# A change to a kernel

A Trainium2 kernel in Tile for eight cores. Each change is traced through the code before it is run; then its result is given, and at the end why.

## The inputs

From the reference program:

~~~python
D_MODEL = 1024
BATCH = 1
SEQ = 1024
DEPTH = 1
N_META = 16
ATTN_WIDTH = D_MODEL // 2
SSM_WIDTH = D_MODEL - ATTN_WIDTH
N_ATTN_HEADS = 4
QK_DIM = ATTN_WIDTH // N_ATTN_HEADS // 2
V_DIM = 2 * QK_DIM
ROT_DIM = QK_DIM // 4
ROPE_THETA = 500000.0
SSM_GROUP = 16
N_SSM_GROUPS = SSM_WIDTH // SSM_GROUP
SSM_STATE = 64
D_FF = -(-8 * D_MODEL // (3 * 256)) * 256
Q_BLOCK = 128
EPS = 1e-6
QK_COLS = N_ATTN_HEADS * QK_DIM
V_COLS = N_ATTN_HEADS * V_DIM
IN_COLS = 4 * QK_COLS + V_COLS + SSM_WIDTH
kernel_name = "hybrid_diffattn_s5_parallel_heads"
_first_inputs = setup_float32
_narrow_inputs = setup_float32
~~~

The reference program's inputs, by name, type and shape, before any split over the cores:

~~~text
x: bfloat16 [1, 1024, 1024]
meta: bfloat16 [16, 1024]
pre_mix_g: bfloat16 [1, 1024]
w_in: bfloat16 [1, 1024, 2048]
lambda_q1: bfloat16 [1, 64]
lambda_k1: bfloat16 [1, 64]
lambda_q2: bfloat16 [1, 64]
lambda_k2: bfloat16 [1, 64]
subln_g: bfloat16 [1, 128]
a_re: bfloat16 [1, 32, 64]
a_im: bfloat16 [1, 32, 64]
log_dt: bfloat16 [1, 32]
b_re: bfloat16 [1, 32, 64, 16]
b_im: bfloat16 [1, 32, 64, 16]
c_re: bfloat16 [1, 32, 16, 64]
c_im: bfloat16 [1, 32, 16, 64]
d_skip: bfloat16 [1, 512]
w_glu: bfloat16 [1, 512, 512]
b_glu: bfloat16 [1, 512]
ssm_out_g: bfloat16 [1, 512]
w_out: bfloat16 [1, 1024, 1024]
post_mix_g: bfloat16 [1, 1024]
pre_ffn_g: bfloat16 [1, 1024]
w_gate: bfloat16 [1, 1024, 2816]
w_up: bfloat16 [1, 1024, 2816]
w_down: bfloat16 [1, 2816, 1024]
post_ffn_g: bfloat16 [1, 1024]
~~~

## The kernel

This version passes the check below. Parts that the changes do not touch are left out, as marked.

~~~python
import math
import ml_dtypes
import numpy as np
import concourse.bass as bass
from concourse import mybir
from concourse.replica_groups import get_cc_xor_peer_info
BF = mybir.dt.bfloat16
F32 = mybir.dt.float32
ACT = mybir.ActivationFunctionType
ALU = mybir.AluOpType
AX = mybir.AxisListType
ALL8 = (("core_a", "core_b", "hbm"))
D = 1024
NM = 16
LP = 1040
EPS = 1e-6
# ... lines 17 to 71 left out
def kernel(tc, ins, outs):
# ... lines 73 to 75 left out
    with (
        tc.sbuf_pool(name="sb", bufs=1) as pool,
        tc.psum_pool(name="pp", bufs=1) as pp,
    ):
        _Kernel(nc, tc, ins, out, pool, pp, consts).run()
class _Kernel:
    def __init__(self, nc, tc, ins, out, pool, pp, consts):
        self.nc, self.tc, self.ins, self.out = nc, tc, ins, out
# ... lines 84 to 89 stand in the diff
        if bufs is not None:
            kw["bufs"] = bufs
        if tag is not None:
            kw["tag"] = tag
        return pool.tile(shape, dt, name=name, **kw)
    def bank(self):
        return self.pp.tile([128, 512], F32, name="mm", bufs=6)
    def tbank(self):
# ... lines 98 to 116 stand in the diff
        self.cur = pool
        self.ysend = sb([64, 8, 128], name="ysend")
        self.yrecv = sb([64, 8, 128], name="yrecv")
        self.osend = sb([128, 8, 128], name="osend")
# ... lines 121 to 123 left out
        self.fin = sb([128, 1024], name="fin")
        with tc.manual_schedule():
            group = [list(range(8))]
            with tc.sbuf_pool(name="early", bufs=1) as self.cur:
                with tc.collective(
                    replica_groups=group, shared_outs=[self.yrecv[:], self.orecv[:]], sems=2,
                ) as self.cc:
                    self.loads()
                    self.early()
                    self.glu()
            with tc.sbuf_pool(name="late", bufs=1, reuse_waits="tile") as self.cur:
# ... lines 135 to 141 stand in the diff
                    self.finish()
    def loads(self):
        nc, ins, sb = self.nc, self.ins, self.sb
        xs = [sb([128, 2, 1024], name="xi", bufs=4) for _ in range(4)]
        self.xs = xs
        wraw = sb([128, 8, 320], name="wraw")
        xm = sb([NM, 1024], name="xm")
# ... lines 149 to 151 left out
        xv = ins["x"][0].rearrange("(t p) d -> p t d", p=128)
        blob = sb([128, 1024], name="blob", keep=True)
        self.xm = xm
        nc.sync.dma_start(out=xs[0][:], in_=xv[:, 0:2, :])
        nc.scalar.dma_start(out=blob[:], in_=self.blob_d[:])
        nc.scalar.dma_start(out=xm[:], in_=ins["meta"][:, :])
        self.ident = blob[:, 0:128]
        self.mq = blob[:, 128:256]
        self.mk = blob[:, 256:384]
        self.blob = blob
        self.rep16 = blob[0:16, 512:640]
        self.cidx = blob[:, 640:769]
        self.midx = blob[:, 769:785]
        mhalf = sb([128, 8], F32, name="mhalf", keep=True)
        nc.gpsimd.memset(mhalf[:], -0.5)
        self.mhalf = mhalf
        ones = sb([128, 128], name="ones", keep=True)
        nc.vector.memset(ones[:], 1.0)
        self.ones = ones
        onesf = sb([1, 128], F32, name="onesf", keep=True)
        nc.vector.memset(onesf[:], 1.0)
        self.onesf = onesf
        cs = sb([128, 2, LP], name="cs")
        nc.vector.memset(cs[:, 0], 1.0)
        nc.vector.memset(cs[:, 1], 0.0)
# ... lines 177 to 182 stand in the diff
        self.pid = pid
        head = pid >> 1
        br = pid & 1
        wi = ins["w_in"][0].rearrange("(k p) c -> p k c", p=128)
# ... lines 187 to 189 left out
        nc.sync.dma_start(out=wraw[:, :, 128:192], in_=wi[:, :, bass.ds(pid * 64 + 1536, 64)])
# ... lines 191 to 195 left out
        nc.scalar.dma_start(out=gpre[:], in_=ins["pre_mix_g"][0].rearrange("(k p) -> p k", p=128))
        self.gpre = gpre
        ar = sb([4, 2, 64], name="arow")
        nc.scalar.dma_start(out=ar[:, 0], in_=ins["a_re"][0])
        nc.scalar.dma_start(out=ar[:, 1], in_=ins["a_im"][0])
        self.arow = ar
# ... lines 202 to 207 stand in the diff
        self.b1 = b1
        cn = sb([64, 2, 64], name="cn")
        nc.gpsimd.dma_start(out=cn[:, 0], in_=ins["c_re"][0].rearrange("g h p -> (g h) p"))
        nc.gpsimd.dma_start(out=cn[:, 1], in_=ins["c_im"][0].rearrange("g h p -> (g h) p"))
        self.cn = cn
        dsk = sb([16, 4], name="dsk")
        nc.gpsimd.dma_start(out=dsk[:], in_=ins["d_skip"][0].rearrange("(g h) -> h g", h=16))
# ... lines 215 to 220 left out
        wglu = sb([64, 8, 512], name="wglu", keep=True)
        self.bulk_dma(wglu[:], ins["w_glu"][0].rearrange("(s p) c -> p s c", p=64))
# ... lines 223 to 236 left out
        wo = sb([128, 8, 1024], name="wo", keep=True)
        wov = ins["w_out"][0].rearrange("(k p) c -> p k c", p=128)
# ... lines 239 to 241 left out
        xo = sb([128, 1024], name="xo", keep=True)
        self.bulk_dma(xo[:], ins["x"][0, bass.ds(pid * 128, 128), :])
        self.xo = xo
        pg = sb([128, 1024], name="pg", keep=True)
        self.bulk_dma(pg[:], ins["post_mix_g"][0].partition_broadcast(128))
        p2g = sb([128, 1024], name="p2g", keep=True)
        self.bulk_dma(p2g[:], ins["post_ffn_g"][0].partition_broadcast(128))
        self.pg, self.p2g = pg, p2g
        wg = sb([128, 8, DFF], name="wg", keep=True)
        wgv = ins["w_gate"][0].rearrange("(k p) c -> p k c", p=128)
        for t in range(0, NF, 2):
            e = min(NF, t + 2)
# ... lines 254 to 266 stand in the diff
        for t in range(0, NF, 2):
            e = min(NF, t + 2)
            self.bulk_dma(wd[:, t:e], wdv[:, t:e])
        self.wd = wd
    def ssm_params_mm(self):
        nc, sb = self.nc, self.sb
        V = nc.vector
        dl = sb([4, 4], name="dl")
        V.tensor_scalar(dl[:], self.ident[0:4, 0:4], self.ldt[:], None, ALU.mult)
        ps = self.bank()
        id4 = self.ident[0:4, 0:4]
        for j in range(2):
            for d in range(2):
# ... lines 280 to 287 stand in the diff
        self.sgn = sgn
    def ssm_params_c_mm(self):
        nc, sb = self.nc, self.sb
        A = nc.scalar
        pb = self.bank()
        nc.tensor.matmul(pb[:, 0:64], self.blob[:, 384:512], self.b1[:].rearrange("p a b -> p (a b)"), start=True, stop=True)
        cnr, cni = self.cn[:, 0], self.cn[:, 1]
        id64 = self.ident[0:64, 0:64]
# ... lines 296 to 320 stand in the diff
        marg = sb([128, 4, 16], F32, name="marg")
        turn = sb([128, 2, 4, 16], F32, name="turn")
        mb = self.midx.unsqueeze(1).broadcast_to([128, 4, 16])
        P.tensor_tensor(marg[:], ar[:].unsqueeze(2).broadcast_to([128, 4, 16]), mb, ALU.mult)
        P.tensor_tensor(tau[:], aim, dt[:], ALU.mult)
        P.tensor_scalar(tau[:], tau[:], 1.0 / (2.0 * math.pi), None, ALU.mult)
        P.tensor_tensor(turn[:, 0], tau[:].unsqueeze(2).broadcast_to([128, 4, 16]), mb, ALU.mult)
        P.tensor_scalar(turn[:, 1], turn[:, 0], 0.25, None, ALU.add)
        kk = sb([128, 2, 4, 16], F32, name="kk")
        P.tensor_scalar(kk[:], turn[:], MAGIC, MAGIC, ALU.add, ALU.subtract)
        P.tensor_tensor(turn[:], turn[:], kk[:], ALU.subtract)
        den = sb([128, 4], F32, name="den")
        t4 = sb([128, 4], F32, name="t4")
        P.tensor_tensor(den[:], are, are, ALU.mult)
        P.tensor_tensor(t4[:], aim, aim, ALU.mult)
# ... lines 336 to 349 stand in the diff
        V = nc.vector
        mag, turn, sc, are, aim = self.mag, self.turn, self.sc, self.are, self.aim
        pre = sb([128, 4, 16], F32, name="pre")
        pim = sb([128, 4, 16], F32, name="pim")
        P.tensor_tensor(pre[:], mag[:], sc[:, 1], ALU.mult)
        P.tensor_tensor(pim[:], mag[:], sc[:, 0], ALU.mult)
        rden = self.rden
        nr = sb([128, 4], F32, name="nr")
        P.tensor_scalar(nr[:], pre[:, :, 8], -1.0, None, ALU.add)
# ... lines 359 to 365 left out
        P.tensor_tensor(fr[:], fr[:], t5[:], ALU.add)
# ... lines 367 to 369 left out
        P.tensor_tensor(fi[:], fi[:], t6[:], ALU.subtract)
        P.tensor_tensor(fi[:], fi[:], rden[:], ALU.mult)
        b1, b2 = self.b1, self.b2
        frb = fr[:].unsqueeze(2).broadcast_to([128, 4, 16])
        fib = fi[:].unsqueeze(2).broadcast_to([128, 4, 16])
# ... lines 375 to 380 left out
        P.tensor_tensor(bb[:], bb[:], tb[:], ALU.subtract)
        P.tensor_tensor(bb2[:], frb, b2[:], ALU.mult)
        P.tensor_tensor(tb2[:], fib, b1[:], ALU.mult)
# ... lines 384 to 402 stand in the diff
        mag, pre, pim = self.mag, self.pre, self.pim
        P.tensor_tensor(self.Z[:, :, 0:8, :], self.z1[:], self.z2[:], ALU.subtract)
        dg = sb([128, 4, 128], name="dg")
        P.tensor_tensor(
            dg[:], self.ident.unsqueeze(1).broadcast_to([128, 4, 128]),
            self.pa[:, 12:16].unsqueeze(2).broadcast_to([128, 4, 128]), ALU.mult,
        )
        self.dg = dg
        PA = sb([128, 4, 8], F32, name="PA")
        PB = sb([128, 4, 8], F32, name="PB")
        P.tensor_copy(PA[0:64], pre[0:64, :, 8:16])
        P.tensor_copy(PA[64:128], pim[64:128, :, 8:16])
        P.tensor_copy(PB[0:64], pim[0:64, :, 8:16])
        P.tensor_copy(PB[64:128], pre[64:128, :, 8:16])
        self.PA, self.PB = PA, PB
    def ssm_rot(self):
        nc, sb = self.nc, self.sb
        V, A = nc.vector, nc.scalar
        C2PI = 6.2831845
        rot = sb([128, 4, 129], F32, name="rot")
        kr = sb([128, 4, 129], F32, name="kr")
        cb = self.cidx.unsqueeze(1).broadcast_to([128, 4, 129])
        V.tensor_tensor(rot[:], self.turn[:, 0, :, 15:16].broadcast_to([128, 4, 129]), cb, ALU.mult)
        V.tensor_scalar(kr[:], rot[:], MAGIC, MAGIC, ALU.add, ALU.subtract)
        self.rot, self.kr = rot, kr
    def ssm_rot2(self):
        nc, sb = self.nc, self.sb
        V, A = nc.vector, nc.scalar
        C2PI = 6.2831845
        rot, kr = self.rot, self.kr
        V.tensor_tensor(rot[:], rot[:], kr[:], ALU.subtract)
        V.scalar_tensor_tensor(kr[:], rot[:], -1.0, rot[:], ALU.mult, ALU.max)
        rsin = sb([128, 4, 129], F32, name="rsin")
        rcos = sb([128, 4, 129], F32, name="rcos")
        A.activation(rsin[:], rot[:], ACT.Sin, scale=C2PI)
        A.activation(rcos[:], kr[:], ACT.Sin, scale=-C2PI, bias=self.halfpi[:])
        self.rsin, self.rcos = rsin, rcos
        A.copy(self.rho[:, :, 1:129], self.mag[:, :, 15:16].broadcast_to([128, 4, 128]))
    def ssm_params_b(self):
        nc, sb = self.nc, self.sb
        A = nc.scalar
        Zf = self.Z[:].rearrange("p g i h -> p g (i h)")
        E = sb([128, 4, 2, 128], name="E")
        for gp in range(2):
            pe = self.bank()
            for gg in range(2):
                g = gp * 2 + gg
                for s in range(2):
                    rhs = self.ident if s == 0 else self.blob[:, 384:512]
                    nc.tensor.matmul(pe[:, (gg * 2 + s) * 128:(gg * 2 + s + 1) * 128], Zf[:, g, 0:128], rhs, start=True, stop=True)
            A.copy(E[:, gp * 2:gp * 2 + 2].rearrange("p a b c -> p (a b c)"), pe[:])
        self.E = E
        tp = self.bank()
        for g in range(4):
            nc.tensor.matmul(tp[:, g * 128:(g + 1) * 128], self.ident, self.dg[:, g], start=True, stop=False, skip_group_check=True)
            for j in range(8):
                nc.tensor.matmul(
                    tp[:, g * 128 + j * 16:g * 128 + j * 16 + 16],
                    Zf[:, g, (7 - j) * 16:(7 - j) * 16 + 128],
                    self.cm[:, g * 16:(g + 1) * 16], start=False, stop=True, skip_group_check=True,
                )
        T = sb([128, 4, 128], name="T")
        A.copy(T[:].rearrange("p a b -> p (a b)"), tp[:])
        self.T = T
# ... lines 467 to 490 stand in the diff
        lt = sb([1, 2, 64], F32, name="lt")
        lv = self.lam[:].rearrange("p (a b) c -> p a b c", b=2)
        V.tensor_tensor(lt[:], lv[:, :, 0, :], lv[:, :, 1, :], ALU.mult)
        ls = sb([1, 2], F32, name="ls")
        V.tensor_reduce(ls[:], lt[:], AX.X, ALU.add)
        self.ls = ls
    def lam_b(self):
        nc, sb = self.nc, self.sb
        le = sb([1, 2], F32, name="le")
        nc.scalar.activation(le[:], self.ls[:], ACT.Exp)
        nl = sb([1, 1], F32, name="nl")
        nc.vector.scalar_tensor_tensor(nl[:], le[:, 1:2], -0.2, le[:, 0:1], ALU.add, ALU.subtract)
        self.nl = nl
    def lam_c(self):
        nc, sb = self.nc, self.sb
        pl = self.bank()
# ... lines 507 to 510 left out
    def early(self):
        nc, sb = self.nc, self.sb
        V, A, P = nc.vector, nc.scalar, nc.gpsimd
        wl, xT, raw = self.wl, self.xT, self.wraw
        gb = self.gpre[:].unsqueeze(2)
# ... lines 516 to 521 left out
        U = sb([128, 4, NCH], name="U")
        self.qT, self.kT, self.vt, self.U, self.ut = qT, kT, vt, U, ut
        junk = sb([128, 1024], name="junk", keep=True)
        self.junk = junk
        ssh = [sb([128, 4], F32, name="ssh", bufs=2) for _ in range(2)]
        rh = [sb([128, 4], F32, name="rh", bufs=2) for _ in range(2)]
        rhl = [sb([128, 2, 4], name="rhl", bufs=2) for _ in range(2)]
        ssm_ = sb([NM, 1], F32, name="ssmeta")
        rm = sb([NM, 1], F32, name="rm")
# ... lines 531 to 539 left out
        def scaled(dst, src, n):
            V.tensor_tensor(wl[:, :, dst:dst + n], raw[:, :, src:src + n], gb.broadcast_to([128, 8, n]), ALU.mult)
        def square(i):
            A.activation(junk[:], xtile(i), ACT.Square, scale=1.0 / 32, accum_out=ssh[i // 4][:, i % 4:i % 4 + 1])
        def flip(xi, n, col, X=None):
# ... lines 545 to 547 left out
            src = tp[:].rearrange("p (k c) -> p k c", c=128)[:, :, 0:n]
            if X is A:
                A.copy(xT[:, :, col:col + n], src)
            else:
                V.tensor_copy(xT[:, :, col:col + n], src)
# ... lines 553 to 560 stand in the diff
        def proj_mm(ps, s, col, n):
            for k in range(8):
                nc.tensor.matmul(ps, wl[:, k, s:s + 128], xT[:, k, col:col + n], start=(k == 0), stop=(k == 7))
        def tables(R, col, n, X):
            cr = sb([128, 512], F32, name="cr", bufs=1)
            sr = sb([128, 512], F32, name="sr", bufs=1)
            rs = sb([128, 512], F32, name="rs", bufs=1)
            if X is P:
                A.copy(rs[:, 0:n], R)
            Rx = R if X is V else rs[:, 0:n]
            X.tensor_tensor(cr[:, 0:n], self.cos[:, col:col + n], Rx, ALU.mult)
            X.tensor_tensor(sr[:, 0:n], self.sin[:, col:col + n], Rx, ALU.mult)
            if X is V:
                A.copy(rs[:, 0:n], R)
            return cr, sr, rs
        def rope(p1, p2, tabs, col, n):
            cr, sr, rs = tabs
            t1 = sb([128, 512], name="t1", bufs=2)
            t2 = sb([128, 512], name="t2", bufs=2)
            V.tensor_tensor(t1[:, 0:n], p1, cr[:, 0:n], ALU.mult)
            V.tensor_tensor(t2[:, 0:n], p2, sr[:, 0:n], ALU.mult)
            V.tensor_tensor(kT[0:64, col:col + n], t1[64:128, 0:n], t2[64:128, 0:n], ALU.add)
            if col >= NM:
                V.tensor_tensor(qT[0:64, col - NM:col - NM + n], t1[0:64, 0:n], t2[0:64, 0:n], ALU.add)
            V.tensor_tensor(ut[:, col:col + n], p2, rs[:, 0:n], ALU.mult)
        def rows(ps, h, i, w):
            src = rhl[h][:, :, i] if w == 128 else rml[:]
# ... lines 588 to 596 left out
        def r_rows(h, X):
            R = self.bank()
            for i in range(4):
                rows(R[:, i * 128:(i + 1) * 128], h, i, 128)
            return tables(R[:], NM + h * 512, 512, X)
        def p_half(h, s):
            p = self.bank()
            proj_mm(p[:], s, NM + h * 512, 512)
            return p
        def vproj(h):
            ps = self.bank()
            for a in range(4):
                for k in range(8):
                    c = NM + h * 512 + a * 128
                    nc.tensor.matmul(ps[:, a * 128:(a + 1) * 128], xT[:, k, c:c + 128], wl[:, k, 256:384], start=(k == 0), stop=(k == 7))
            for a in range(4):
                A.activation(vt[:, 1 + h * 4 + a, 0:128], ps[:, a * 128:(a + 1) * 128], ACT.Copy, scale=rh[h][:, a:a + 1])
        def vproj_meta():
            ps = self.bank()
            for k in range(8):
                nc.tensor.matmul(ps[0:NM, 0:128], xT[:, k, 0:NM], wl[:, k, 256:384], start=(k == 0), stop=(k == 7))
            A.activation(vt[0:NM, 0, 0:128], ps[0:NM, 0:128], ACT.Copy, scale=rm[:])
        def chunked():
            uv = ut[:].rearrange("p (c j) -> p j c", j=8)
            for gp in range(2):
                pu = self.bank()
                b = 64 * gp
                for gg in range(2):
                    for j in range(8):
                        nc.tensor.matmul(
                            pu[:, gg * NCH:(gg + 1) * NCH], self.selu[b:b + 64, gg, (7 - j) * 16:(7 - j) * 16 + 128],
                            uv[b:b + 64, j, :], start=(j == 0), stop=(j == 7),
                        )
                A.copy(U[:, gp * 2:gp * 2 + 2, :], pu[:, 0:2 * NCH].rearrange("p (g c) -> p g c", c=NCH))
        square(0)
        square(1)
# ... lines 633 to 708 stand in the diff
        self.probs(3)
        self.lam_c()
        self.attend(2)
        self.attend(3)
        cc = self.cc
        inc = cc.remote_dma_broadcast_einops(self.orecv[:], self.osend[:], remote_sem=cc.sems[1], rearrange="R p S f -> S p R f")
        cc.wait_inc(cc.sems[1], inc, acquire=[self.orecv[:]])
        self.glu_z()
    def ssm_states(self):
        nc, sb = self.nc, self.sb
        V = nc.vector
        U, E = self.U, self.E
        vr = sb([128, 4, 129], F32, name="vr")
        vr2 = sb([128, 4, 129], F32, name="vr2")
        for gp in range(2):
            for s, tab, dst in ((0, self.rcos, vr), (1, self.rsin, vr2)):
                ps = self.bank()
                for gg in range(2):
                    g = gp * 2 + gg
                    nc.tensor.matmul(ps[:, gg * 129:(gg + 1) * 129], E[:, g, s, :], U[:, g, 0:129], start=True, stop=True)
                V.tensor_tensor(dst[:, gp * 2:gp * 2 + 2, :], ps[:, 0:258].rearrange("p (a b) -> p a b", b=129), tab[:, gp * 2:gp * 2 + 2, :], ALU.mult)
        self.vr, self.vr2 = vr, vr2
    def ssm_scan(self):
        nc, sb = self.nc, self.sb
        V = nc.vector
        vr, vr2 = self.vr, self.vr2
        V.tensor_tensor(vr[:], vr[:], vr2[:], ALU.add)
        w = sb([128, 4, 129], F32, name="w")
        V.tensor_tensor_scan(
            w[:].rearrange("p a b -> p (a b)"), self.rho[:].rearrange("p a b -> p (a b)"),
            vr[:].rearrange("p a b -> p (a b)"), 0.0, ALU.mult, ALU.add,
        )
# ... lines 741 to 747 stand in the diff
        V, A = nc.vector, nc.scalar
        U, XA, XB = self.U, self.XA, self.XB
        yp = self.bank()
        for g in range(4):
            o = yp[:, g * 128:(g + 1) * 128]
            nc.tensor.matmul(o, self.T[:, g, :], U[:, g, 2:130], start=True, stop=False)
            nc.tensor.matmul(o, self.G[:, g].rearrange("p a b -> p (a b)"), XA[:, g, :], start=False, stop=False)
            nc.tensor.matmul(o, self.G2[:, g].rearrange("p a b -> p (a b)"), XB[:, g, :], start=False, stop=True)
        ys = sb([128, 4, 128], name="ys")
        A.copy(ys[:].rearrange("p a b -> p (a b)"), yp[:])
        self.ys = ys
    def ssm_gelu(self):
        nc = self.nc
        A = nc.scalar
        ys = self.ys
        for hf in range(2):
            yo = self.bank()
            for j in range(8):
                ov = yo[0:64, :].rearrange("p (c j) -> p j c", j=8)[:, j, :]
                for g in range(4):
                    nc.tensor.matmul(
                        ov, self.sely[:, j, (3 - g) * 16:(3 - g) * 16 + 64], ys[:, g, hf * 64:(hf + 1) * 64],
                        start=(g == 0), stop=(g == 3),
                    )
            A.activation(self.ysend[:, hf * 4:hf * 4 + 4, :].rearrange("p a b -> p (a b)"), yo[0:64, :], ACT.Gelu)
        cc = self.cc
        inc = cc.remote_dma_broadcast_einops(self.yrecv[:], self.ysend[:], remote_sem=cc.sems[0], rearrange="R p S f -> S p R f")
        cc.wait_inc(cc.sems[0], inc, acquire=[self.yrecv[:]])
    def qmax_tile(self, i):
        nc, sb = self.nc, self.sb
        V = nc.vector
# ... lines 779 to 785 left out
        for c in range(nch):
            lo, hi = c * 512, min(K, c * 512 + 512)
            ps = self.bank()
# ... lines 789 to 801 left out
    def qmax_rows(self, half):
# ... lines 803 to 806 left out
        dst = self.qT[64:65, half * 512:(half + 1) * 512]
# ... lines 808 to 811 left out
    def probs(self, grp):
        nc, sb = self.nc, self.sb
        A = nc.scalar
# ... lines 815 to 822 left out
        for j0 in range(0, b + 1, 2):
            ps = self.bank()
# ... lines 825 to 835 left out
            A.activation(
                pt[:, j0:j0 + 2, :].rearrange("p a b -> p (a b)")[:, 0:n], ps[:, 0:n], ACT.Exp, scale=0.125,
# ... lines 838 to 841 left out
    def attend(self, grp):
        nc, sb = self.nc, self.sb
        V = nc.vector
# ... lines 845 to 847 left out
        for t in range(2):
            i = grp * 2 + t
            po = self.bank()
            nc.tensor.matmul(po[:, 0:129], ptm[:, t * 128:(t + 1) * 128], vt[0:NM, 0, :], start=True, stop=False)
            for j in range(i + 1):
                o = 0 if j == b else t * 128
# ... lines 854 to 860 stand in the diff
        yt = self.tbank()
        for s in range(8):
            nc.tensor.transpose(yt[:, s * 64:(s + 1) * 64], self.yrecv[:, s, :], self.ident[0:64, 0:64])
        zp = self.bank()
        nc.tensor.matmul(zp[:], self.ones[0:1, :], self.bg[:], start=True, stop=False)
        for s in range(8):
# ... lines 867 to 872 stand in the diff
        A.activation(self.junk[:, 0:512], y2[:], ACT.Square, scale=0.5 * 512 ** -0.5, accum_out=ssy[:])
        self.ssy, self.y2 = ssy, y2
    def glu(self):
# ... lines 876 to 882 stand in the diff
        for k in range(4):
            nc.tensor.transpose(tp[:, k * 128:(k + 1) * 128], yn[:, k * 128:(k + 1) * 128], self.ident)
        ynT = sb([128, 4, 128], name="ynT", keep=True)
        V.tensor_tensor(
            ynT[:], tp[:, 0:512].rearrange("p (a b) -> p a b", b=128),
            self.og[:].unsqueeze(2).broadcast_to([128, 4, 128]), ALU.mult,
        )
        self.ynT = ynT
    def mix(self):
        nc, sb = self.nc, self.sb
        V, A, P = nc.vector, nc.scalar, nc.gpsimd
        sgf = sb([128, 1], F32, name="sgf")
        P.tensor_scalar(sgf[:], self.sg[:], 0.8, None, ALU.mult)
        ms = [self.bank(), self.bank()]
        for k in range(4, 8):
            for hf in range(2):
                nc.tensor.matmul(ms[hf][:], self.ynT[:, k - 4, :], self.wo[:, k, hf * 512:(hf + 1) * 512], start=(k == 4), stop=False)
        ov = self.orecv[:].rearrange("p (h b) v -> p h b v", b=2)
        od = sb([128, 4, 128], F32, name="od")
        V.scalar_tensor_tensor(od[:], ov[:, :, 1, :], self.nlam[:], ov[:, :, 0, :], ALU.mult, ALU.add)
        sq = sb([128, 4, 128], F32, name="sq")
# ... lines 904 to 910 stand in the diff
        for k in range(4):
            nc.tensor.transpose(tp[:, k * 128:(k + 1) * 128], on[:, k, :], self.ident)
        onT = sb([128, 4, 128], name="onT")
        V.tensor_scalar(onT[:].rearrange("p a b -> p (a b)"), tp[:, 0:512], sgf[:], None, ALU.mult)
        for hf in range(2):
            for k in range(4):
                nc.tensor.matmul(ms[hf][:], onT[:, k, :], self.wo[:, k, hf * 512:(hf + 1) * 512], start=False, stop=(k == 3))
# ... lines 918 to 927 stand in the diff
        V.tensor_scalar(hn[:, 512:1024], hres[:, 512:1024], r[:], None, ALU.mult)
        tp = self.tbank()
        for hf in range(2):
            for k in range(hf * 4, hf * 4 + 4):
                nc.tensor.transpose(tp[:, k * 128:(k + 1) * 128], hn[:, k * 128:(k + 1) * 128], self.ident)
            V.tensor_tensor(
                self.h2[:, 0, hf * 4:hf * 4 + 4], tp[:, hf * 512:hf * 512 + 512].rearrange("p (k c) -> p k c", c=128),
                self.fg[:, hf * 4:hf * 4 + 4].unsqueeze(2).broadcast_to([128, 4, 128]), ALU.mult,
            )
# ... lines 937 to 954 stand in the diff
            c = slice(hf * 512, hf * 512 + 512)
            V.scalar_tensor_tensor(out[:, c], mg[:, c], r[:], base[:, c], ALU.mult, ALU.add)
    def pair_send(self, dst, src, sem):
        tc, cc = self.tc, self.cc
        for arm in tc.SwitchCoreId([mybir.EngineType.Pool], n=256):
            peer = get_cc_xor_peer_info(arm.logical % 128, 1, node_id_4=arm.node_id_4)
            cc.remote_dma(
                dst, src, remote_sem=sem, pid=peer.peer_pid,
                routing_id=peer.peer_routing_id, dma_engine_mask=peer.peer_dma_mask,
            )
            cc.wait_inc(sem, bin(peer.peer_dma_mask).count("1"), acquire=[dst])
    def ffn(self):
        nc, sb = self.nc, self.sb
# ... lines 968 to 974 stand in the diff
                banks[t] = self.bank()
            bv = banks[t][:].rearrange("p (w s c) -> p w s c", w=2, s=2)
            for j, w in enumerate((self.wg, self.wu)):
                for k in range(8):
                    o = bv[:, j] if s is None else bv[:, j, s]
                    mv = h2[:, :, k, :] if s is None else h2[:, s, k, :]
                    nc.tensor.matmul(o, w[:, k, t * 128:(t + 1) * 128], mv, start=(k == 0), stop=(k == 7))
        def act(t):
            b = banks[t]
            g = sb([128, 256], name="g", bufs=3)
            A.activation(g[:], b[:, 0:256], ACT.Silu)
            V.tensor_tensor(f[:, t].rearrange("p a b -> p (a b)"), b[:, 256:512], g[:], ALU.mult)
        for t in range(NOWN):
            gate_up(t, 0)
        for t in range(NOWN):
            gate_up(t, 1)
            act(t)
# ... lines 992 to 997 stand in the diff
                nc.tensor.matmul(po[hf][:], f[:, t, 1, :], self.wd[:, t, hf * 512:(hf + 1) * 512], start=(t == 0), stop=(t == NF - 1))
            A.copy(self.psend[:, hf * 512:(hf + 1) * 512], po[hf][:])
        self.pair_send(self.precv[:], self.psend[:], self.cc.sems[1])
        pm = [self.bank(), self.bank()]
        for hf in range(2):
            for t in range(NF):
                nc.tensor.matmul(pm[hf][:], f[:, t, 0, :], self.wd[:, t, hf * 512:(hf + 1) * 512], start=(t == 0), stop=False)
        for hf in range(2):
            nc.tensor.matmul(pm[hf][:], self.ident, self.precv[:, hf * 512:(hf + 1) * 512], start=False, stop=True)
        ft = sb([128, 1024], F32, name="ft")
        self.residual(pm, self.p2g, self.hres, self.fin, ft, "f")
# ... lines 1009 to 1033 stand in the diff
~~~

## The check

Each version is built for the chip and then run in the instruction-level simulator with its race detector on. The run must end, and the outputs must be finite and agree with the reference within bounds. A version can fail by a data race, a semaphore race, a deadlock, NaN or inf, wrong values, a read of memory that it has not written, or a refusal by the build. The simulator fills memory that was never written with NaN and refuses most reads of bytes that still belong to an earlier tile. Tile gives a tile its slot at its first write; tiles of one tag take their slots in the order in which the code first writes them, while other ready work may be reordered; a deadlock over slots is found when the kernel is built.

## Change 1, to the kernel above

~~~diff
--- before.py
+++ after.py
@@ -84,6 +84,7 @@
         self.pool, self.pp = pool, pp
         self.blob_d, self.rope_d, self.sel_d = consts
         self.bulk = []
+        self.gate = None
     def sb(self, shape, dt=BF, name=None, bufs=None, tag=None, keep=False):
         pool = self.pool if keep else self.cur
         kw = {}
@@ -98,19 +99,20 @@
         return self.pp.tile([128, 1024], BF, name="tp", bufs=2)
     def bulk_dma(self, out, in_):
         ins = self.nc.sync.dma_start(out=out, in_=in_)
-        if len(self.bulk) >= 2:
+        if self.gate is not None:
+            self.tc.add_manual_dep(
+                ins.ins, self.gate.ins.name,
+                mybir.DependencyInfo(mybir.DependencyClass.Sync, mybir.DependencyReason.DATA),
+                reason="after the attention exchange",
+            )
+            self.gate = None
+        elif len(self.bulk) >= 2:
             self.tc.add_manual_dep(
                 ins.ins, self.bulk[-2].ins.name,
                 mybir.DependencyInfo(mybir.DependencyClass.Sync, mybir.DependencyReason.DATA),
                 reason="few bulk loads in flight",
             )
         self.bulk.append(ins)
-    def rstd(self, ss, name, width=1):
-        nc = self.nc
-        r = self.sb([128, width], F32, name=name)
-        nc.gpsimd.tensor_scalar(r[:], ss, EPS, None, ALU.add)
-        nc.gpsimd.tensor_tensor(r[:], r[:], self.mhalf[:, 0:width], ALU.pow)
-        return r
     def run(self):
         nc, tc, pool = self.nc, self.tc, self.pool
         sb = self.sb
@@ -135,7 +137,7 @@
                 self.loads2()
                 with tc.collective(
                     replica_groups=group, shared_outs=[self.h2[:, 1], self.precv[:], self.gath[:]],
-                    sems=3, stream="tail",
+                    sems=6, stream="tail",
                 ) as self.cc:
                     self.mix()
                     self.ffn()
@@ -177,6 +179,10 @@
         nc.vector.memset(wl[:, :, 128:256], 0.0)
         halfpi = sb([128, 1], F32, name="halfpi")
         nc.vector.memset(halfpi[:], math.pi / 2)
+        epsc = sb([128, 1], F32, name="epsc", keep=True)
+        nc.vector.memset(epsc[:], EPS)
+        self.epsc = epsc
+        self.warm1 = sb([128, 1], F32, name="warm1", keep=True)
         self.halfpi = halfpi
         self.cos, self.sin = cs[:, 0], cs[:, 1]
         pid = nc.sync.partition_id()
@@ -202,6 +208,7 @@
         ldt = sb([4, 1], name="ldt")
         nc.scalar.dma_start(out=ldt[:], in_=ins["log_dt"][0].unsqueeze(1))
         self.ldt = ldt
+        nc.scalar.activation(self.warm1[:], halfpi[:], ACT.Exp)
         b1 = sb([128, 4, 16], name="b1")
         nc.gpsimd.dma_start(out=b1[0:64], in_=ins["b_re"][0].rearrange("g p h -> p g h"))
         nc.gpsimd.dma_start(out=b1[64:128], in_=ins["b_im"][0].rearrange("g p h -> p g h"))
@@ -254,13 +261,14 @@
             self.bulk_dma(wg[:, :, t * 128:e * 128], wgv[:, :, t * 128:e * 128])
         self.wg = wg
     def loads2(self):
+        self.gate = self.last_o
         wu = self.sb([128, 8, DFF], name="wu")
         wuv = self.ins["w_up"][0].rearrange("(k p) c -> p k c", p=128)
         for t in range(0, NF, 2):
             e = min(NF, t + 2)
             self.bulk_dma(wu[:, :, t * 128:e * 128], wuv[:, :, t * 128:e * 128])
         self.wu = wu
-        self.gath = self.sb([128, 8, 1024], name="gath")
+        self.gath = self.sb([128, 4, 8, 256], name="gath")
         self.psend = self.sb([128, 1024], name="psend")
         wd = self.sb([128, NF, 1024], name="wd")
         wdv = self.ins["w_down"][0].rearrange("(k p) c -> p k c", p=128)
@@ -280,8 +288,12 @@
                 nc.tensor.matmul(ps[d * 64:(d + 1) * 64, j * 4:j * 4 + 4], self.arow[:, j, :], id4, start=True, stop=True)
         nc.tensor.matmul(ps[:, 8:12], self.ones[0:4, :], dl[:], start=True, stop=True)
         nc.tensor.matmul(ps[:, 12:16], self.rep16, self.dsk[:], start=True, stop=True)
+        self.pa_ps = ps
+    def ssm_params_pa(self):
+        sb = self.sb
+        V = self.nc.vector
         pa = sb([128, 16], F32, name="pa")
-        V.tensor_copy(pa[:], ps[:, 0:16])
+        V.tensor_copy(pa[:], self.pa_ps[:, 0:16])
         self.pa = pa
         sgn = sb([128, 1], F32, name="sgn")
         V.tensor_copy(sgn[:], self.blob[:, 785:786])
@@ -296,25 +308,28 @@
         for o, (lo, hi) in ((64, (cnr, cnr)), (128, (cni, cni)), (192, (cnr, cni))):
             nc.tensor.matmul(pb[0:64, o:o + 64], lo, id64, start=True, stop=True)
             nc.tensor.matmul(pb[64:128, o:o + 64], hi, id64, start=True, stop=True)
+        self.pb = pb
+    def ssm_params_c_ev(self):
+        sb = self.sb
+        A = self.nc.scalar
+        pb = self.pb
         b2 = sb([128, 4, 16], F32, name="b2")
         A.copy(b2[:].rearrange("p a b -> p (a b)"), pb[:, 0:64])
         self.b2 = b2
         sgn = self.sgn
-        cs2 = sb([128, 128], F32, name="cs2")
-        cc2 = sb([128, 128], F32, name="cc2")
+        cs2 = sb([128, 64], F32, name="cs2")
+        cc2 = sb([128, 64], F32, name="cc2")
         cm = sb([128, 64], name="cm")
         A.activation(cm[:], pb[:, 192:256], ACT.Copy, scale=sgn[:])
-        A.copy(cc2[:], pb[:, 64:192])
-        A.activation(cs2[:], pb[:, 64:192], ACT.Copy, scale=sgn[:])
+        A.copy(cc2[:], pb[:, 128:192])
+        A.activation(cs2[:], pb[:, 64:128], ACT.Copy, scale=sgn[:])
         self.cm, self.cc2, self.cs2 = cm, cc2, cs2
     def ssm_params_a(self):
         nc, sb = self.nc, self.sb
         P = nc.gpsimd
-        A = nc.scalar
         pa = self.pa
         are, aim = pa[:, 0:4], pa[:, 4:8]
-        dt = sb([128, 4], F32, name="dt")
-        A.activation(dt[:], pa[:, 8:12], ACT.Exp)
+        dt = self.dt
         ar = sb([128, 4], F32, name="ar")
         tau = sb([128, 4], F32, name="tau")
         P.tensor_tensor(ar[:], are, dt[:], ALU.mult)
@@ -336,14 +351,22 @@
         P.tensor_tensor(den[:], den[:], t4[:], ALU.add)
         self.den = den
         self.marg, self.turn, self.are, self.aim = marg, turn, are, aim
-    def ssm_params_act(self):
+    def ssm_params_dt(self):
+        dt = self.sb([128, 4], F32, name="dt")
+        self.nc.scalar.activation(dt[:], self.pa[:, 8:12], ACT.Exp)
+        self.dt = dt
+    def ssm_params_mag(self):
         nc, sb = self.nc, self.sb
         A = nc.scalar
         mag = sb([128, 4, 16], F32, name="mag")
         A.activation(mag[:], self.marg[:], ACT.Exp)
+        self.mag = mag
+    def ssm_params_act(self):
+        nc, sb = self.nc, self.sb
+        A = nc.scalar
         sc = sb([128, 2, 4, 16], F32, name="sc")
         A.activation(sc[:], self.turn[:], ACT.Sin, scale=6.2831845)
-        self.mag, self.sc = mag, sc
+        self.sc = sc
     def ssm_params_a2(self):
         nc, sb = self.nc, self.sb
         P = nc.gpsimd
@@ -384,19 +407,20 @@
         P.tensor_tensor(bb2[:], bb2[:], tb2[:], ALU.add)
         self.pre, self.pim = pre, pim
         self.bbs = (bb, bb2)
-    def ssm_params_z(self):
+    def ssm_params_z(self, gs):
         nc, sb = self.nc, self.sb
         P = nc.gpsimd
         mag, pre, pim = self.mag, self.pre, self.pim
         bb, bb2 = self.bbs
         Z = self.Z
-        z1 = sb([128, 4, 8, 16], F32, name="z1", tag="s512", bufs=2)
-        z2 = sb([128, 4, 8, 16], F32, name="z2", tag="s512", bufs=2)
+        if 0 in gs:
+            self.z1 = sb([128, 4, 8, 16], F32, name="z1", tag="s512", bufs=2)
+            self.z2 = sb([128, 4, 8, 16], F32, name="z2", tag="s512", bufs=2)
+        z1, z2 = self.z1, self.z2
         s3 = [128, 8, 16]
-        for g in range(4):
+        for g in gs:
             P.tensor_tensor(z1[:, g], pre[:, g, 0:8].unsqueeze(2).broadcast_to(s3), bb[:, g].unsqueeze(1).broadcast_to(s3), ALU.mult)
             P.tensor_tensor(z2[:, g], pim[:, g, 0:8].unsqueeze(2).broadcast_to(s3), bb2[:, g].unsqueeze(1).broadcast_to(s3), ALU.mult)
-        self.z1, self.z2 = z1, z2
     def ssm_params_z2(self):
         nc, sb = self.nc, self.sb
         P = nc.gpsimd
@@ -467,24 +491,24 @@
     def ssm_params_c(self):
         nc, sb = self.nc, self.sb
         P = nc.gpsimd
-        V = nc.vector
-        cc2, cs2, PA, PB = self.cc2, self.cs2, self.PA, self.PB
-        cre, cim = cc2[:, 0:64], cc2[:, 64:128]
-        c1s, c2s = cs2[:, 0:64], cs2[:, 64:128]
-        sh = [128, 4, 8, 16]
+        cim, cre, PA, PB = self.cc2, self.cs2, self.PA, self.PB
         s3 = [128, 8, 16]
         G = sb([128, 4, 8, 16], name="G")
+        ga = sb([128, 4, 8, 16], F32, name="ga", tag="s512", bufs=2)
+        gb = sb([128, 4, 8, 16], F32, name="gb", tag="s512", bufs=2)
+        for g in range(4):
+            gs = slice(g * 16, (g + 1) * 16)
+            P.tensor_tensor(ga[:, g], PA[:, g].unsqueeze(2).broadcast_to(s3), cre[:, gs].unsqueeze(1).broadcast_to(s3), ALU.mult)
+            P.tensor_tensor(gb[:, g], PB[:, g].unsqueeze(2).broadcast_to(s3), cim[:, gs].unsqueeze(1).broadcast_to(s3), ALU.mult)
+        P.tensor_tensor(G[:], ga[:], gb[:], ALU.subtract)
+        self.G = G
+    def ssm_params_g2(self):
+        nc, sb = self.nc, self.sb
+        pg = self.bank()
+        nc.tensor.matmul(pg[:], self.blob[:, 384:512], self.G[:].rearrange("p g a b -> p (g a b)"), start=True, stop=True)
         G2 = sb([128, 4, 8, 16], name="G2")
-        for X, dst, ca, cb_, op in ((P, G, c1s, cim, ALU.subtract), (P, G2, c2s, cre, ALU.add)):
-            ga = sb(sh, F32, name="ga", tag="s512", bufs=2)
-            gb = sb(sh, F32, name="gb", tag="s512", bufs=2)
-            for g in range(4):
-                ca_ = ca[:, g * 16:(g + 1) * 16].unsqueeze(1).broadcast_to(s3)
-                cbb = cb_[:, g * 16:(g + 1) * 16].unsqueeze(1).broadcast_to(s3)
-                X.tensor_tensor(ga[:, g], PA[:, g].unsqueeze(2).broadcast_to(s3), ca_, ALU.mult)
-                X.tensor_tensor(gb[:, g], PB[:, g].unsqueeze(2).broadcast_to(s3), cbb, ALU.mult)
-            X.tensor_tensor(dst[:], ga[:], gb[:], op)
-        self.G, self.G2 = G, G2
+        nc.scalar.copy(G2[:].rearrange("p g a b -> p (g a b)"), pg[:])
+        self.G2 = G2
     def lam_a(self):
         nc, sb = self.nc, self.sb
         V = nc.vector
@@ -553,8 +577,7 @@
         def flip_tile(i, X=None):
             flip(xtile(i), 128, NM + i * 128, X)
         def rstd_of(ss, r, w):
-            P.tensor_scalar(r, ss, EPS, None, ALU.add)
-            P.tensor_tensor(r, r, self.mhalf[0:r.shape[0], 0:w], ALU.pow)
+            P.tensor_scalar(r, ss, EPS, -0.5, ALU.add, ALU.pow)
         def split(r, hi, lo):
             V.tensor_copy(hi, r)
             V.tensor_tensor(lo, r, hi, ALU.subtract)
@@ -633,76 +656,82 @@
         flip_tile(0)
         flip_tile(1)
         flip(self.xm[:], NM, 0)
+        A.activation(junk[0:NM, :], self.xm[:], ACT.Square, scale=1.0 / 32, accum_out=ssm_[:])
+        self.ssm_params_mm()
         scaled(128, 8, 8)
         scaled(136, 0, 8)
-        scaled(0, 0, 128)
         scaled(192, 72, 8)
         scaled(200, 64, 8)
-        self.ssm_params_mm()
+        self.ssm_params_pa()
+        scaled(0, 0, 128)
+        self.ssm_params_dt()
         self.ssm_params_a()
+        square(2)
+        self.ssm_params_mag()
+        square(3)
+        self.ssm_params_c_mm()
         flip_tile(2)
         flip_tile(3)
-        square(2)
-        square(3)
-        A.activation(junk[0:NM, :], self.xm[:], ACT.Square, scale=1.0 / 32, accum_out=ssm_[:])
+        self.ssm_params_act()
+        self.ssm_params_c_ev()
+        rstd_of(ssh[0][:], rh[0][:], 4)
+        rstd_of(ssm_[:], rm[:], 1)
         scaled(160, 128, 32)
         scaled(224, 160, 32)
-        self.ssm_params_act()
-        rstd_of(ssh[0][:], rh[0][:], 4)
-        rstd_of(ssm_[:], rm[:], 1)
-        scaled(256, 192, 128)
         rden = sb([128, 4], F32, name="rden")
         V.reciprocal(rden[:], self.den[:])
         self.rden = rden
         split(rh[0][:], rhl[0][:, 0], rhl[0][:, 1])
         split(rm[:], rml[:, 0:1], rml[:, 1:2])
+        self.ssm_rot()
         p1 = p_half(0, 0)
         square(4)
-        self.ssm_params_c_mm()
         self.ssm_params_a2()
         flip_tile(4)
         flip_tile(5)
         square(5)
         square(6)
         square(7)
+        self.ssm_params_z((0, 1))
         rstd_of(ssh[1][:], rh[1][:], 4)
+        self.ssm_params_z((2, 3))
         tabs = r_rows(0, V)
         p2 = p_half(0, 128)
         flip_tile(6)
-        self.ssm_rot()
+        flip_tile(7)
+        scaled(256, 192, 128)
         rope(p1[:], p2[:], tabs, NM, 512)
-        flip_tile(7)
         split(rh[1][:], rhl[1][:, 0], rhl[1][:, 1])
-        self.ssm_params_z()
         proj_meta()
-        vproj_meta()
-        tabs = r_rows(1, P)
-        vproj(0)
         p1 = p_half(1, 0)
         self.ssm_params_z2()
+        self.ssm_rot2()
+        p2 = p_half(1, 128)
+        tabs = r_rows(1, V)
+        vproj_meta()
+        vproj(0)
+        rope(p1[:], p2[:], tabs, NM + 512, 512)
+        self.ssm_params_b()
+        self.ssm_params_c()
+        chunked()
         for i in range(4):
             self.qmax_tile(i)
-        self.ssm_rot2()
-        p2 = p_half(1, 128)
+        self.ssm_states()
         self.qmax_rows(0)
         self.lam_a()
         self.probs(0)
         self.probs(1)
-        rope(p1[:], p2[:], tabs, NM + 512, 512)
         self.lam_b()
-        self.ssm_params_b()
-        self.ssm_params_c()
-        chunked()
-        self.qmax_tile(4)
-        self.ssm_states()
         vproj(1)
         self.ssm_scan()
+        self.qmax_tile(4)
         self.qmax_tile(5)
+        self.ssm_params_g2()
+        self.ssm_out()
         self.qmax_tile(6)
         self.attend(0)
-        self.ssm_out()
+        self.ssm_gelu()
         self.qmax_tile(7)
-        self.ssm_gelu()
         self.qmax_rows(1)
         self.attend(1)
         self.probs(2)
@@ -741,7 +770,7 @@
         XA = sb([128, 4, 128], name="XA")
         XB = sb([128, 4, 128], name="XB")
         V.tensor_tensor(XA[:], w[:, :, 1:129], self.rcos[:, :, 1:129], ALU.mult)
-        V.scalar_tensor_tensor(XB[:], w[:, :, 1:129], -1.0, self.rsin[:, :, 1:129], ALU.mult, ALU.mult)
+        V.tensor_tensor(XB[:], w[:, :, 1:129], self.rsin[:, :, 1:129], ALU.mult)
         self.XA, self.XB = XA, XB
     def ssm_out(self):
         nc, sb = self.nc, self.sb
@@ -854,7 +883,7 @@
                 nc.tensor.matmul(po[:, 0:129], pt[:, j, o:o + 128], vt[:, 1 + j, :], start=False, stop=(j == i))
             rl = sb([128, 1], F32, name="rl", bufs=2)
             V.reciprocal(rl[:], po[:, 128:129])
-            V.tensor_scalar(self.osend[:, i, :], po[:, 0:128], rl[:], None, ALU.mult)
+            self.last_o = V.tensor_scalar(self.osend[:, i, :], po[:, 0:128], rl[:], None, ALU.mult)
     def glu_z(self):
         nc, sb = self.nc, self.sb
         V, A, P = nc.vector, nc.scalar, nc.gpsimd
@@ -867,6 +896,7 @@
             nc.tensor.matmul(zp[:], self.yrecv[:, s, :], self.wglu[:, s, :], start=False, stop=(s == 7))
         th = sb([128, 512], F32, name="th")
         A.activation(th[:], zp[:], ACT.Tanh, scale=0.5)
+        A.activation(self.warm1[:], self.epsc[:], ACT.Rsqrt)
         y2 = sb([128, 512], F32, name="y2")
         V.scalar_tensor_tensor(y2[:], th[:], 1.0, yt[:, 0:512], ALU.add, ALU.mult)
         ssy = sb([128, 1], F32, name="ssy")
@@ -876,7 +906,8 @@
         nc, sb = self.nc, self.sb
         V, A, P = nc.vector, nc.scalar, nc.gpsimd
         y2 = self.y2
-        r = self.rstd(self.ssy[:], "ry")
+        r = sb([128, 1], F32, name="ry")
+        A.activation(r[:], self.ssy[:], ACT.Rsqrt, bias=self.epsc[:])
         yn = sb([128, 512], name="yn")
         V.tensor_scalar(yn[:], y2[:], r[:], 0.5, ALU.mult, ALU.mult)
         tp = self.tbank()
@@ -904,7 +935,8 @@
         A.activation(sq[:].rearrange("p a b -> p (a b)"), od[:].rearrange("p a b -> p (a b)"), ACT.Square, scale=128 ** -0.5)
         so = sb([128, 4], F32, name="so")
         V.tensor_reduce(so[:], sq[:], AX.X, ALU.add)
-        r = self.rstd(so[:], "ro", 4)
+        r = sb([128, 4], F32, name="ro")
+        A.activation(r[:], so[:], ACT.Rsqrt, bias=self.epsc[:])
         on = sb([128, 4, 128], name="on")
         V.tensor_tensor(on[:], od[:], r[:].unsqueeze(2).broadcast_to([128, 4, 128]), ALU.mult)
         tp = self.tbank()
@@ -918,10 +950,10 @@
         hres = sb([128, 1024], F32, name="hres")
         mg = sb([128, 1024], F32, name="mg")
         self.residual(ms, self.pg, self.xo, hres, mg, "m")
-        s3 = sb([128, 2], F32, name="s3")
+        s3 = sb([128, 3], F32, name="s3")
         for hf in range(2):
             c = slice(hf * 512, hf * 512 + 512)
-            A.activation(self.junk[:, c], hres[:, c], ACT.Square, scale=1.0 / 32, accum_out=s3[:, hf:hf + 1])
+            self.sq_half(hres[:, c], s3, hf)
         r = self.rstd2(s3, "h")
         hn = sb([128, 1024], name="hn")
         A.activation(hn[:, 0:512], hres[:, 0:512], ACT.Copy, scale=r[:])
@@ -937,18 +969,21 @@
         self.hres = hres
         self.pair_send(self.h2[:, 1], self.h2[:, 0], self.cc.sems[0])
     def rstd2(self, s, name):
-        nc = self.nc
         r = self.sb([128, 1], F32, name="r2" + name)
-        nc.vector.scalar_tensor_tensor(r[:], s[:, 0:1], EPS, s[:, 1:2], ALU.add, ALU.add)
-        nc.gpsimd.tensor_tensor(r[:], r[:], self.mhalf[:, 0:1], ALU.pow)
+        self.nc.scalar.activation(r[:], s[:, 1:2], ACT.Rsqrt, bias=s[:, 2:3])
         return r
+    def sq_half(self, src, s, hf):
+        A = self.nc.scalar
+        A.activation(self.junk[:, hf * 512:hf * 512 + 512], src, ACT.Square, scale=1.0 / 32, accum_out=s[:, hf:hf + 1])
+        if hf == 0:
+            A.activation(s[:, 2:3], s[:, 0:1], ACT.Identity, bias=self.epsc[:])
     def residual(self, banks, gain, base, out, mg, name):
         nc = self.nc
         V, A = nc.vector, nc.scalar
-        s = self.sb([128, 2], F32, name="s2" + name)
+        s = self.sb([128, 3], F32, name="s2" + name)
         for hf in range(2):
             c = slice(hf * 512, hf * 512 + 512)
-            A.activation(self.junk[:, c], banks[hf][:], ACT.Square, scale=1.0 / 32, accum_out=s[:, hf:hf + 1])
+            self.sq_half(banks[hf][:], s, hf)
             V.tensor_tensor(mg[:, c], banks[hf][:], gain[:, c], ALU.mult)
         r = self.rstd2(s, name)
         for hf in range(2):
@@ -968,7 +1003,7 @@
         V, A, P = nc.vector, nc.scalar, nc.gpsimd
         f = sb([128, NF, 2, 128], name="f")
         h2 = self.h2
-        NOWN = 4
+        NOWN = 6
         banks = {}
         def gate_up(t, s):
             if t not in banks:
@@ -992,6 +1027,7 @@
         for t in range(NOWN, NF):
             gate_up(t, None)
             act(t)
+        A.activation(self.warm1[:], self.epsc[:], ACT.Rsqrt)
         po = [self.bank(), self.bank()]
         for hf in range(2):
             for t in range(NF):
@@ -1009,25 +1045,29 @@
     def finish(self):
         nc, tc, cc = self.nc, self.tc, self.cc
         gath = self.gath
-        sem = cc.sems[2]
+        NP = 4
+        W = 1024 // NP
         for arm in tc.SwitchCoreId([mybir.EngineType.Pool], n=256):
             base = arm.logical % 128
-            if arm.logical % 8:
-                peer = get_cc_xor_peer_info(base, arm.logical % 8, node_id_4=arm.node_id_4)
-                cc.remote_dma(
-                    gath[:, arm.logical % 8, :], self.fin[:], remote_sem=sem, pid=peer.peer_pid,
-                    routing_id=peer.peer_routing_id, dma_engine_mask=peer.peer_dma_mask,
-                )
-            else:
-                total = 0
-                for r in range(1, 8):
-                    peer = get_cc_xor_peer_info(base + r, r, node_id_4=arm.node_id_4)
-                    total += bin(peer.peer_dma_mask).count("1")
-                cc.wait_inc(sem, total, acquire=[gath[:]])
+            for q in range(NP):
+                c = slice(q * W, (q + 1) * W)
+                sem = cc.sems[2 + q]
+                if arm.logical % 8:
+                    peer = get_cc_xor_peer_info(base, arm.logical % 8, node_id_4=arm.node_id_4)
+                    cc.remote_dma(
+                        gath[:, q, arm.logical % 8, :], self.fin[:, c], remote_sem=sem, pid=peer.peer_pid,
+                        routing_id=peer.peer_routing_id, dma_engine_mask=peer.peer_dma_mask,
+                    )
+                else:
+                    total = 0
+                    for r in range(1, 8):
+                        peer = get_cc_xor_peer_info(base + r, r, node_id_4=arm.node_id_4)
+                        total += bin(peer.peer_dma_mask).count("1")
+                    cc.wait_inc(sem, total, acquire=[gath[:, q]])
         with tc.If(self.pid == 0):
             nc.sync.dma_start(out=self.out[0, 0:128, :], in_=self.fin[:])
-            for r, e in ((1, 3), (3, 5), (5, 8)):
+            for q in range(NP):
                 nc.sync.dma_start(
-                    out=self.out[0, r * 128:e * 128, :].rearrange("(r p) d -> p r d", p=128),
-                    in_=gath[:, r:e, :],
+                    out=self.out[0, 128:1024, q * W:(q + 1) * W].rearrange("(r p) d -> p r d", p=128),
+                    in_=gath[:, q, 1:8, :],
                 )
~~~

### Trace

1. The hunks in order.
   - `__init__`, `bulk_dma`: new `self.gate`, used once as a manual dependency; method `rstd` removed.
   - `run`: tail collective `sems` 3 to 6.
   - `loads`: `epsc` and `warm1`, `[128, 1]` F32, keep; one early Exp into `warm1`.
   - `loads2`: gate set to `last_o`; `gath` becomes `[128, 4, 8, 256]`.
   - `ssm_params_mm` split off `ssm_params_pa`; `c_mm` split off `c_ev`; `cs2`, `cc2` halved to 64 columns; `a`/`act` split into `dt`, `mag`, `act`.
   - `ssm_params_z(gs)`: z1, z2 (tag `s512`, bufs=2) filled in two calls.
   - `ssm_params_c`: only G; `ssm_params_g2` makes G2 by a matmul into one bank.
   - `rstd_of`: one Pool instruction. `early`: call order changed, second table on V.
   - `XB`: sign dropped. `attend`: records `last_o`.
   - `glu_z`, `glu`, `mix`, `rstd2`, `residual`: Rsqrt on ScalarE, third statistic column.
   - `ffn`: `NOWN` 4 to 6, a warming Rsqrt.
   - `finish`: four column pieces, semaphores 2 to 5.

2. Gate. Can the first `wu` load wait for something behind it on the sync queue? `self.gate = self.last_o` is set in `loads2`, after `early()` and `glu()`. attend(3), t=1, i=7 makes the last `self.last_o = V.tensor_scalar(self.osend[:, i, :], ...)`. All its inputs come from code before `loads2`, so nothing it needs sits behind that load. The first call takes the gate branch and sets `self.gate = None`; the second takes the `elif` with `self.bulk[-2]`, a `wg`-group load already issued. The order is acyclic. Reuse of early bytes by `wu` still rests on the pool's `reuse_waits="tile"`, which the gate does not replace.

3. New parameter names. `ssm_params_mm` writes `pa_ps`; `ssm_params_pa` reads columns 0:16 and writes `sgn`. Then `dt` reads `pa[:, 8:12]`, `a` reads `self.dt`, `mag` reads `marg`, `act` reads `turn`. `c_ev` reads `sgn` and `pb` after both were made and writes `b2` before `a2` reads it. `self.rden` is set before `a2`; `ssm_rot` reads the final `turn`; `rot2` reads `mag`. Each name is written before its first read. Neither `ssm_params_pa` nor `ssm_params_a` keeps a use of a dropped local in the printed lines.

4. G and G2. Is the matmul form the same mathematics? In the old code, G = PA·sgn·cre − PB·cim and G2 = PA·sgn·cim + PB·cre. Now `cim, cre = self.cc2, self.cs2`, where cc2 = `pb[:, 128:192]` (cim) and cs2 = sgn·`pb[:, 64:128]` (sgn·cre). G is unchanged. `blob[:, 384:512]` made b2 from b1. Since bb = fr·b1 − fi·b2 must give the real part above and the imaginary part below, b2 = [b_im; −b_re], so the matrix maps [a; b] to [b; −a]. With sgn = [1; −1], the sign that makes G the real part above and minus the imaginary part below, G = [Re; −Im] and old G2 = [Im; Re]. The product gives [−Im; −Re] = −G2. The sign removed from `XB` compensates exactly: (−G2)·(+w·rsin) = G2·(−w·rsin). Moving G is bf16 `[128, 512]`, output one 2 KiB fp32 bank, ScalarE copies it. The pair of edits agrees.

5. Tag `s512`, bufs=2. First writes run z1, z2, ga, gb. z1 and z2 are created under `if 0 in gs`, filled for g=0,1, then 2,3 after one small Pool operation, and read in `ssm_params_z2`. ga and gb are first written in `ssm_params_c`, later than that read. G's subtraction ends their use. No slot waits on a later reader.

6. PSUM banks in `early`, tag `mm`, six slots. `pa_ps` is freed by the `pa` copy and `pb` by `c_ev`. First half: p1, R, p2, freed by `tables` and `rope`. Second half: p1, p2, R, the meta V bank, the vproj(0) bank: five before `rope` frees p1 and p2; R, meta and vproj have their readers issued before that. `ssm_params_b` follows. g2 and out take one bank each, both copied out directly. Six suffice. `cr`, `sr`, `rs` with bufs=1: rope 0 and `proj_meta` are issued before `r_rows(1, V)`, and with X as V `Rx = R` is a single PSUM input beside SBUF `cos`, legal; rs is written before `rope` reads it.

7. Moved reads in `early`. The split of `rh[1]` precedes `r_rows(1, V)`. `chunked` reads `ut` after both ropes; `ssm_states` has E, U, rcos and rsin from earlier calls. qmax for tiles 0 to 3 now has more of kT ready than before. Closed by the call list.

8. Statistics. `P.tensor_scalar(r, ss, EPS, -0.5, ALU.add, ALU.pow)` equals the two former operations, all in SBUF. `sq_half(…, 0)` writes column 0 by accumulation, then column 2 = column 0 + EPS; hf=1 writes column 1; `rstd2` takes Rsqrt(column 1 + column 2). Both `s3` and `s` are `[128, 3]`, so every column read is written. `ry` and `ro` use `epsc`, memset in `loads`. Arguments are positive, so no NaN. `warm1` is written only, from `halfpi` or `epsc`, both memset before.

9. Rsqrt as an operand. Does the builder accept it? The Trainium skill's ScalarE page lists Rsqrt as an enum member with known accuracy issues, and advises a reciprocal followed by Sqrt. It states no refusal and gives no size for the error. A refusal by the library, or an error beyond the bounds, stays possible; no printed line decides it. This is an open risk.

10. `ffn`. NOWN=6: t=0 to 5 take all six `mm` slots. The `ms` banks were last read in the `mix` residual, before. Then `gate_up(0, 1)`, `act(0)` frees slot 0, and so on to t=5; t=6 takes the slot freed by act(0). NF is 11, so the range holds. Within a bank the start flag clears bits for the whole bank, per the Trainium skill's PSUM page, but every eight-step group is finished before another starts there, so only completed data is left and stays. `psend` banks follow the last acts.

11. `finish`. W=256. Core r sends `fin[:, 0:256]` … `fin[:, 768:1024]` to `gath[:, q, r, :]`, `[128, 256]` both sides, on sems 2, 3, 4, 5; sems 0 and 1 stay with `pair_send`, and six exist. Core 0 waits per q for the sum over r=1..7 of mask bits on that piece's own semaphore, so one piece's increments cannot satisfy another's wait. The output DMA reads `gath[:, q, 1:8, :]` (`[128, 7, 256]`) into rows 128:1024, matching `(r p) d -> p r d`. Slot r=0 is never read, and `fin` fills rows 0:128. The acquire `gath[:, q]` covers each read.

12. Space. `gath` keeps 16 KiB per partition, `cs2` and `cc2` shrink by 256 bytes each, and `epsc` and `warm1` add a few bytes. No growth to speak of.

13. Weighing. The paired sign change, the slots, the bank counts and the split semaphores all close. The riskiest new access is the four-piece gather, closed by `cc.wait_inc(sem, total, acquire=[gath[:, q]])` with `sem = cc.sems[2 + q]`. What remains is the unresolved acceptance and accuracy of Rsqrt, a possible refusal and not a traced one. The forecast is a pass.

Verdict before the run: it passes the check (chance of passing: 74 in 100).

### Result

The version was refused by the build.

~~~text
AssertionError: tensor_scalar on nc.gpsimd: op0=add and op1=pow must each be one of bypass, add, subtract, mult, max, min, is_equal, is_gt, is_ge, is_le, is_lt, the Pool engine's TENSOR_SCALAR op set (neuron-cc: NCC_IXCG966 "Instruction engine check failed (Pool)"; a bit-vector op pair is a Vector-engine-only form there, NCC_IBIR766). not_equal and the bit-vector ops run on nc.vector.tensor_scalar; divide, pow, mod and abs_max on neither engine's tensor_scalar
~~~

## Trying a fix

The message refuses a `tensor_scalar` on `nc.gpsimd` with op0=add and op1=pow, because pow is outside the Pool engine's TENSOR_SCALAR set. The change put that pair into `rstd_of`: `P.tensor_scalar(r, ss, EPS, -0.5, ALU.add, ALU.pow)`. Its first call, `rstd_of(ssh[0][:], rh[0][:], 4)`, stops the build. Step 8 compared only the arithmetic and did not ask whether the engine offers the operation. The message bars pow from `tensor_scalar` on Vector too, so moving the line there would not help. The repair has to supply (ss + EPS) to the power -0.5 in another form. The passing version did so with a Pool add and a Pool `tensor_tensor` against `mhalf`, which `loads` still fills with -0.5. No other printed `tensor_scalar` uses pow, so this helper is the only place.

~~~diff
--- before.py
+++ after.py
@@ -578,5 +578,6 @@
             flip(xtile(i), 128, NM + i * 128, X)
         def rstd_of(ss, r, w):
-            P.tensor_scalar(r, ss, EPS, -0.5, ALU.add, ALU.pow)
+            P.tensor_scalar(r, ss, EPS, None, ALU.add)
+            P.tensor_tensor(r, r, self.mhalf[0:r.shape[0], 0:w], ALU.pow)
         def split(r, hi, lo):
             V.tensor_copy(hi, r)
~~~

Both restored instructions were accepted and gave right values in the passing version, and `mhalf` covers widths 4 and 1 on 128 and 16 partitions. No tile or space is added. The main risk is a fault hidden behind this one: the `Rsqrt` activations in `glu_z`, `glu`, `mix` and `rstd2` are built later, and the builder may refuse them for the known accuracy issues. The reordered banks and the four-piece gather carry smaller risks. Chance of passing: 66 in 100.

The patched version was refused by the build.

~~~text
ValueError: The Reciprocal and the Rsqrt activation functions have known accuracy issues. Switch to `nc.vector.reciprocal()` (with subsequent nc.scalar.activation(Sqrt) if appropriate)
~~~

### A second try, on top of the first

The first try's cause was right and its fault is gone: the build now gets past `rstd_of` and shows a second fault that the first one hid, the risk left open in step 9. The message refuses the `Rsqrt` activation function itself, whatever the operands. The change introduced it at five printed places: the warming call in `glu_z`, `ry` in `glu`, `ro` in `mix`, `rstd2`, and the warming call in `ffn`. The first one built is in `glu_z`, and curing only that one would expose the next. The repair has to supply 1/sqrt(s + EPS) through allowed functions. `Sqrt` with the same bias on ScalarE, followed by `reciprocal` on Vector, is the form the message names. It keeps the folded EPS and the third statistic column. Both warming calls become `Sqrt` too, so they still name the function used next.

~~~diff
--- before.py
+++ after.py
@@ -898,5 +898,5 @@
         th = sb([128, 512], F32, name="th")
         A.activation(th[:], zp[:], ACT.Tanh, scale=0.5)
-        A.activation(self.warm1[:], self.epsc[:], ACT.Rsqrt)
+        A.activation(self.warm1[:], self.epsc[:], ACT.Sqrt)
         y2 = sb([128, 512], F32, name="y2")
         V.scalar_tensor_tensor(y2[:], th[:], 1.0, yt[:, 0:512], ALU.add, ALU.mult)
@@ -909,5 +909,6 @@
         y2 = self.y2
         r = sb([128, 1], F32, name="ry")
-        A.activation(r[:], self.ssy[:], ACT.Rsqrt, bias=self.epsc[:])
+        A.activation(r[:], self.ssy[:], ACT.Sqrt, bias=self.epsc[:])
+        V.reciprocal(r[:], r[:])
         yn = sb([128, 512], name="yn")
         V.tensor_scalar(yn[:], y2[:], r[:], 0.5, ALU.mult, ALU.mult)
@@ -938,5 +939,6 @@
         V.tensor_reduce(so[:], sq[:], AX.X, ALU.add)
         r = sb([128, 4], F32, name="ro")
-        A.activation(r[:], so[:], ACT.Rsqrt, bias=self.epsc[:])
+        A.activation(r[:], so[:], ACT.Sqrt, bias=self.epsc[:])
+        V.reciprocal(r[:], r[:])
         on = sb([128, 4, 128], name="on")
         V.tensor_tensor(on[:], od[:], r[:].unsqueeze(2).broadcast_to([128, 4, 128]), ALU.mult)
@@ -972,5 +974,6 @@
     def rstd2(self, s, name):
         r = self.sb([128, 1], F32, name="r2" + name)
-        self.nc.scalar.activation(r[:], s[:, 1:2], ACT.Rsqrt, bias=s[:, 2:3])
+        self.nc.scalar.activation(r[:], s[:, 1:2], ACT.Sqrt, bias=s[:, 2:3])
+        self.nc.vector.reciprocal(r[:], r[:])
         return r
     def sq_half(self, src, s, hf):
@@ -1029,5 +1032,5 @@
             gate_up(t, None)
             act(t)
-        A.activation(self.warm1[:], self.epsc[:], ACT.Rsqrt)
+        A.activation(self.warm1[:], self.epsc[:], ACT.Sqrt)
         po = [self.bank(), self.bank()]
         for hf in range(2):
~~~

No printed `Rsqrt` remains. Each square root takes a sum of squares plus EPS, so it is positive and its reciprocal is finite. The reciprocal runs in place on a small SBUF tile, ordered by Tile, and adds no tile or bank. The new rounding is small beside the bf16 steps. Left are faults still hidden behind the build: the six-bank `ffn`, the gate, and the four-piece gather with its semaphores. Chance of passing: 77 in 100.

The patched version passed the check.

The runs confirm that pow on `tensor_scalar` and `Rsqrt` were two build refusals, and that the patched version passes; it was not run on a chip. The patch cures both for the check, giving up the one-instruction `rstd_of` and the ScalarE-only root. The second try says that `Sqrt` followed by `reciprocal` is the form the message names. The message names the two in the other order, `reciprocal` first and `Sqrt` after it. "name the function used next" is false: `Square` comes between. "Each square root takes a sum of squares plus EPS" is too: the warming calls take EPS alone.

## Why change 1 failed

The builder allows an ALU operation per instruction and engine, so equal arithmetic does not make a form legal. In the printed lines before the change, `pow` stood only in a Pool `tensor_tensor` against `mhalf`, which kept it legal.

The second rule is the builder's own: it rejects the enum member `Rsqrt` for its accuracy. The Trainium skill's ScalarE page gives the warning and the substitute. The earlier kernel used no such activation, since its `rstd` and `rstd2` took the root by `pow` on Pool.

On a chip. The build refuses this version, so no program exists and nothing reaches a chip.

The trace in hindsight. Step 8 went wrong. It closed the fused line with "equals the two former operations, all in SBUF", which tests the arithmetic and the memory but not whether the instruction takes `pow`. The removed lines were the clue: two instructions and a constant tile `mhalf`, where a scalar -0.5 would have been the obvious form. In the printed passing code `pow` appears only in `tensor_tensor`.

Step 9 named the second fault as an open risk, and the run after the first try showed it to be a refusal. The advice it cited, to use a reciprocal and a `Sqrt`, was the clue that the form might be barred, and the patched version uses those two operations in the other order. Step 13 named Rsqrt as all that remained, and so passed over the `pow` line a second time; it then forecast a pass with the Rsqrt question unsettled. Step 7 holds: `scaled(160, …)` and `scaled(224, …)` do precede `p_half(0, 128)`.

To carry over. When a change fuses two instructions into one, check each ALU operation against the set that the engine permits for that instruction; `pow` accepted in `tensor_tensor` is no evidence for `tensor_scalar`. Treat an activation function that is listed with known accuracy issues and a substitute as one that the builder may refuse.
